# A change to a kernel

A Trainium2 kernel in Tile. Each change is traced through the code before it is run; then its result is given, and at the end why.

## The inputs

From the reference program:

~~~python
D_MODEL = 2048
BATCH = 1
SEQ = 256
DEPTH = 2
CHUNK = 64
Q_BLOCK = 128
N_MIXERS = 2
CONV_WIDTH = 31
N_HEADS = 16
QK_NOPE_DIM = 128
QK_ROPE_DIM = 64
V_HEAD_DIM = 128
Q_LORA_RANK = 512
KV_LORA_RANK = 512
D_FF = 4 * D_MODEL
ROPE_THETA = 10000.0
NORM_EPS = 1e-6
LN_EPS = 1e-5
N_CONV_LAYERS = (DEPTH + 1) // 2
N_MLA_LAYERS = DEPTH // 2
kernel_name = "hybrid_conformer_conv_mla_sqrelu_trunk"
_drawn_inputs = setup_inputs
def setup_inputs(seed: int = 0) -> dict:
    key = jax.random.key(seed)
    ks = iter(jax.random.split(key, 32))
    f32 = jnp.float32
    def dense(shape, fan_in):
        return jax.random.normal(next(ks), shape, f32) * (fan_in ** -0.5)
    def gain(shape):
        return 1.0 + 0.02 * jax.random.normal(next(ks), shape, f32)
    def bias(shape):
        return 0.02 * jax.random.normal(next(ks), shape, f32)
    Nc, Nm, D = N_CONV_LAYERS, N_MLA_LAYERS, D_MODEL
    x = jax.random.normal(next(ks), (BATCH, SEQ, D), f32)
    positions = jnp.broadcast_to(jnp.arange(SEQ, dtype=jnp.int32)[None, :], (BATCH, SEQ))
    return {
        "x": x,
        "positions": positions,
        "norm_mixer_g": gain((DEPTH, D)),
        "norm_mlp_g": gain((DEPTH, D)),
        "conv_w_pw1": dense((Nc, D, 2 * D), D),
        "conv_b_pw1": bias((Nc, 2 * D)),
        "conv_w_dw": dense((Nc, CONV_WIDTH, D), CONV_WIDTH),
        "conv_b_dw": bias((Nc, D)),
        "conv_ln_g": gain((Nc, D)),
        "conv_ln_b": bias((Nc, D)),
        "conv_w_pw2": dense((Nc, D, D), D),
        "conv_b_pw2": bias((Nc, D)),
        "mla_w_in": dense((Nm, D, Q_LORA_RANK + KV_LORA_RANK + QK_ROPE_DIM), D),
        "mla_q_norm_g": gain((Nm, Q_LORA_RANK)),
        "mla_kv_norm_g": gain((Nm, KV_LORA_RANK)),
        "mla_w_q_up": dense((Nm, Q_LORA_RANK, N_HEADS * (QK_NOPE_DIM + QK_ROPE_DIM)), Q_LORA_RANK),
        "mla_w_kv_up": dense((Nm, KV_LORA_RANK, N_HEADS * (QK_NOPE_DIM + V_HEAD_DIM)), KV_LORA_RANK),
        "mla_w_o": dense((Nm, N_HEADS * V_HEAD_DIM, D), N_HEADS * V_HEAD_DIM),
        "mlp_w1": dense((DEPTH, D, D_FF), D),
        "mlp_w2": dense((DEPTH, D_FF, D), D_FF),
        "final_norm_g": gain((D,)),
    }
def setup_inputs(seed=0):
    import zlib
    import numpy as np
    out = dict(_drawn_inputs(seed))
    spreads = {}
    factors = {'norm_mixer_g': 4.019,
     'conv_b_pw1': 4.105,
     'conv_ln_g': 3.94,
     'conv_ln_b': 4.626,
     'conv_b_pw2': 2.671,
     'mla_q_norm_g': 8.0,
     'mla_kv_norm_g': 8.0,
     'final_norm_g': 2.905}
    for name, (base, spread) in spreads.items():
        noise = np.random.default_rng([zlib.crc32(name.encode()), seed]).standard_normal(out[name].shape)
        drawn = base * np.exp(spread * noise) if base else spread * noise
        out[name] = __import__('jax').numpy.asarray(drawn.astype(out[name].dtype))
    for name, factor in factors.items():
        out[name] = (out[name] * factor).astype(out[name].dtype)
    return out
~~~

## The kernel

This version passes the check below. Parts that the changes do not touch are left out, as marked.

~~~python
import math
from contextlib import ExitStack
from fractions import Fraction
import concourse.bass as bass
import concourse.tile as tile
from concourse import mybir
from concourse._compat import with_exitstack
from concourse.masks import make_identity
F32 = mybir.dt.float32
F32R = mybir.dt.float32r
BF16 = mybir.dt.bfloat16
I32 = mybir.dt.int32
# ... lines 13 to 15 left out
P = 128
D = 2048
KC = D // P
T = 2
S = T * P
FF = 4 * D
NB = 512
NNB = D // NB
W = 31
PAD = W - 1
H = 16
DN = 128
# ... lines 28 to 32 left out
PARTS = 4
PAD_CONST = 24
PAD_VECS = 16
PAD_SMALL = 8
PAD_RIGHT = 40
PAD_XT = 16
PAD_ASIDE = 16
PAD_KV = 48
PAD_STATS = 48
PAD_O = 16
WB = 6
LOOK = WB // 2 - 1
LAST_PE = 18
BUT_ONE_PE = 8
SIDE = 2
LAST_SIDE = (3, 6, 6)
JOIN = 14
LEAD = 7
# ... lines 51 to 60 stand in the diff
EPS = 1e-6
LN_EPS = 1e-5
SCALE = (DN + DR) ** -0.5
NEG = -1.0e30
TWO_PI = 2.0 * math.pi
def two_pi_parts(n, bits=6):
    rest = Fraction("6.283185307179586476925286766559005768394338798750")
    parts, lsb = [], Fraction(1, 8)
    for _ in range(n):
        q = (rest // lsb) * lsb
        parts.append(float(q))
        rest -= q
        lsb /= 1 << bits
    return parts
PI_PARTS = two_pi_parts(9)
@with_exitstack
def trunk_kernel(
# ... lines 78 to 97 left out
    mlp_w1: bass.AP,
    mlp_w2: bass.AP,
# ... lines 100 to 102 left out
):
# ... lines 104 to 107 left out
    wpool = ctx.enter_context(tc.tile_pool(name="wpool", bufs=2))
    small = ctx.enter_context(tc.tile_pool(name="small", bufs=1))
    psum, psum_cx = {}, [ExitStack()]
    def repool(name, **banks):
        psum_cx[0].close()
        psum_cx[0] = ExitStack()
        psum.clear()
        for kind, n in banks.items():
            psum[kind] = psum_cx[0].enter_context(tc.tile_pool(name=kind + name, bufs=n, space=PSUM, reuse_waits="tile"))
# ... lines 117 to 123 left out
    def nm(s):
        uid[0] += 1
        return f"{s}_{uid[0]}"
    def acc_tile():
        return psum["acc"].tile([P, NB], F32, tag="acc", name=nm("acc"))
    def tr_tile():
        return psum["tr"].tile([P, NB], F32, tag="tr", name=nm("tr")) if "tr" in psum else acc_tile()
    def load(srcs, nj, pool=None):
        shape = [P, nj, sum(src.shape[-1] for src in srcs)]
        if pool is None:
            raw = wpool.tile(shape, F32, tag="raw", name=nm("raw"), bufs=3)
        else:
            raw = pool.tile(shape, F32, tag="more", name=nm("raw"), bufs=1)
        at = 0
        for src in srcs:
            nc.sync.dma_start(raw[:, :, at : at + src.shape[-1]], src)
            at += src.shape[-1]
        return raw
    def split_half(raw, h, eng):
        _, nj, cols = raw.shape
        js = slice(h * nj // 2, (h + 1) * nj // 2)
        hi = wpool.tile([P, nj // 2, cols], F32R, tag="hi", name=nm("hi"), bufs=WB)
        lo = wpool.tile([P, nj // 2, cols], F32R, tag="lo", name=nm("lo"), bufs=WB)
        nc.scalar.activation(hi, raw[:, js, :], AF.Copy)
        eng.tensor_tensor(lo, raw[:, js, :], hi.bitcast(F32), op=ALU.subtract)
        return hi, lo
    def split(raw, eng):
        half = raw.shape[1] // 2
        parts = [split_half(raw, h, eng) for h in range(2)]
# ... lines 153 to 158 left out
    def rows(w, k0, nk, c0, n):
        return w[k0 * P : (k0 + nk) * P, c0 : c0 + n].rearrange(
            "(j p) n -> p j n", p=P
        )
# ... lines 163 to 166 left out
    def hi_part(ps, hi, scale=1.0):
        nc.scalar.activation(hi, ps, AF.Copy, scale=scale)
    def lo_part(ps, hi, lo, scale=None):
        if scale is None:
# ... lines 171 to 175 left out
    def rsqrt(ms, n, eps, name):
# ... lines 177 to 179 left out
        nc.vector.tensor_scalar(v, ms, scalar1=eps, scalar2=None, op0=ALU.add)
# ... lines 181 to 184 left out
        nc.vector.scalar_tensor_tensor(out=y, in0=t, scalar=1.5, in1=y, op0=ALU.add, op1=ALU.mult)
# ... lines 186 to 189 left out
    def keep_warm(src, n):
        pt = acc_tile()
        for i in range(n):
            nc.tensor.transpose(pt[:, i % 4 * P : (i % 4 + 1) * P], src, ident)
    def rms_rstd(ssq, n_parts, dim, name):
        ms = small.tile([P, T], F32, tag=f"ms{name}", name=nm("ms"))
        if n_parts > 1:
            nc.vector.tensor_reduce(ms, ssq, axis=AX.X, op=ALU.add)
# ... lines 198 to 201 left out
    def to_T(src, k0, hi, lo, gain, pt=None):
        pt = pt if pt is not None else tr_tile()
        for j in range(2):
            for t in range(T):
                nc.tensor.transpose(
                    pt[:, j * S + t * P : j * S + (t + 1) * P],
                    src[:, t, (k0 + j) * P : (k0 + j + 1) * P],
# ... lines 209 to 216 left out
    xs = main.tile([P, T, D], F32, name="xs")
    for h in range(2):
        for t in range(T):
            (nc.sync, nc.scalar)[t].dma_start(
                xs[:, t, h * (D // 2) : (h + 1) * (D // 2)],
                x[0, t * P : (t + 1) * P, h * (D // 2) : (h + 1) * (D // 2)],
# ... lines 223 to 229 left out
        at = 0
# ... lines 231 to 238 left out
        at = 0
# ... lines 240 to 242 left out
    n_vecs, n_vecs2 = (sum(r for _, r in v) for v in (vec_rows, vec_rows2))
# ... lines 244 to 249 left out
    def right_pool(name, bufs):
        xt_cx[0].close()
        xt_cx[0] = ExitStack()
        return xt_cx[0].enter_context(tc.tile_pool(name=name, bufs=bufs, side="right", reuse_waits="tile"))
    ctx.callback(lambda: xt_cx[0].close())
    def open_xt(name, pad=0):
        pool = right_pool(name, 1)
        xt[:] = [
            pool.tile([P, KC // NNB, 2 * S], F32R, name=nm("xt")) for _ in range(NNB)
# ... lines 259 to 261 left out
    xh = lambda k: xt[k // 4][:, k % 4, :S]
# ... lines 263 to 265 left out
    xh_kt = lambda k, t: xh(k)[:, t * P : (t + 1) * P]
    xl_kt = lambda k, t: xl(k)[:, t * P : (t + 1) * P]
    def residual_stage(last, gain, r_scale=None):
        ssq = small.tile([P, T, NNB], F32, tag="ssq", name=nm("ssq"), bufs=2) if last else None
        def add(n, ps, t):
            sl = slice(n * NB, (n + 1) * NB)
            if r_scale is None:
                nc.vector.tensor_tensor(xs[:, t, sl], ps[t], xs[:, t, sl], op=ALU.add)
            else:
                nc.vector.scalar_tensor_tensor(
                    out=xs[:, t, sl], in0=ps[t], scalar=r_scale[:, t : t + 1], in1=xs[:, t, sl],
                    op0=ALU.mult, op1=ALU.add,
                )
        def prepare(n, only=None):
            sl = slice(n * NB, (n + 1) * NB)
            if last:
                if gain is not None:
                    for j in range(2):
                        to_T(xs, 4 * n + 2 * j, xh, xl, gain)
                for t in range(T) if only is None else [only]:
                    nc.scalar.activation(spare[-1](), xs[:, t, sl], AF.Square, accum_out=ssq[:, t, n : n + 1])
        return ssq, add, prepare
    def product_A(w, k_lo, nk, hi, lo, add, prepare, blocks=range(NNB), due=(), finish=None, before=None):
        due = list(due)
        for n in blocks:
            ps = [acc_tile() for _ in range(T)]
            n_end = 3 if finish is not None and n == blocks[-1] else 0
# ... lines 293 to 297 left out
            for u in range(nk // 4):
                wjs.append(load_split([rows(w, k_lo + 4 * u, 4, n * NB, NB)], 4))
# ... lines 300 to 304 left out
                while due:
                    prepare(due.pop(0))
                if u == 0 and n_end:
                    before()
            if n_end:
                for t in range(T):
                    for u in range(nk // 4 - n_end, nk // 4):
                        products(u, t)
                    add(n, ps, t)
                    prepare(n, t)
                    finish(t)
            else:
                for t in range(T):
                    add(n, ps, t)
                due.append(n)
        while due:
            prepare(due.pop(0))
    NPAIR = FF // P // PARTS // 2
    A11, A22, A12, S3, S1, S2, S4 = range(7)
    class Unit:
# ... lines 325 to 332 stand in the diff
        return [hi, lo]
    def split_into(parts, src):
        nc.scalar.activation(parts[0], src, AF.Copy)
        nc.vector.tensor_tensor(parts[1], src, parts[0].bitcast(F32), op=ALU.subtract)
    def stream(chunks, todo, blocked, pool):
        units = list(dict.fromkeys(unit for unit, _ in chunks))
        raws, parts, homes = {}, {}, {}
        def start(home):
            if len(raws) < len(units):
                unit = units[len(raws)]
                homes[unit] = home
                raws[unit] = load([unit.src], unit.nj, home)
        done = [0]
        def next_step():
            if todo and (todo[0] not in blocked or blocked[todo[0]]()):
                todo.pop(0)()
        def prep():
            n = done[0]
            if n == len(chunks):
                return
# ... lines 353 to 363 stand in the diff
            start(home)
        for n, (unit, c) in enumerate(chunks):
            chunk = unit.chunks[c]
            while done[0] < min(n + WB, len(chunks)):
                for _ in range(2 if len(todo) > 4 else 1):
                    next_step()
                prep()
            if done[0] == len(chunks):
                for fn in todo[: 2 if n < len(chunks) - 1 else None]:
                    todo.remove(fn)
                    fn()
            chunk.run(parts[unit])
            if chunk.now is not None:
                chunk.now()
            todo += chunk.after
        while todo:
            todo.pop(0)()
# ... lines 381 to 387 stand in the diff
            return first_tiles.pop("f", None) or mp.tile([P, 8, P], F32, tag="W", name=nm("W"), bufs=1)
        def up_units(hs, q, p, extra):
            sevens = SEVENS[layer][q]
# ... lines 391 to 396 stand in the diff
                        split_into(parts[h], raw[:, 8 * h : 8 * h + 8, :])
                    def run(parts):
                        if not ps:
# ... lines 400 to 411 stand in the diff
                    def out():
                        if b == 0:
                            held["u"] = u_tile()
                        nc.scalar.activation(held["u"][:, b, :], ps[0], AF.Relu)
# ... lines 416 to 422 stand in the diff
                n_s[0] += 1
# ... lines 424 to 429 stand in the diff
                    nc.scalar.activation(v, v, AF.Square)
                    held["src"], shape = v, [P, 2, S]
                held["hl"] = [mp.tile(shape, F32R, tag="s" + c, name=nm("s" + c), bufs=N_S) for c in "hl"]
            def forms():
                if p in sevens:
                    f = held["f"]
                    nc.vector.tensor_tensor(
                        f[:, 4:6, :], f[:, 0:1, :].broadcast_to([P, 2, P]), f[:, 1:3, :], op=ALU.subtract
                    )
                    nc.vector.tensor_tensor(f[:, 6, :], f[:, 1, :], f[:, 5, :], op=ALU.subtract)
                    nc.vector.tensor_tensor(f[:, 7, :], f[:, 3, :], f[:, 6, :], op=ALU.subtract)
# ... lines 441 to 446 stand in the diff
            sevens = SEVENS[layer][q]
            last_seven = max(sevens)
            last_plain = max((p for p in range(NPAIR) if p not in sevens), default=None)
            last = q == PARTS - 1
            if last and not made_stage:
                made_stage.append(residual_stage(True, next_gain, r2))
            nssq, _, prepare = made_stage[0] if last else (None, None, None)
            na, nb = 2 * n2, 2 * n2 + 1
            ends = (1, nb), (1, na), (0, nb), (0, na)
            banks, seen = held
            outs = {(1, nb): "P2", (1, na): "Q3", (0, nb): "P4", (0, na): "Q0"}
            tail = last and n2 == NNB // 2 - 1 and finish is not None
            kept, kept_uv = [], []
            def xs_add(n, src, t):
                sl = slice(n * NB, (n + 1) * NB)
                nc.vector.scalar_tensor_tensor(
                    out=xs[:, t, sl], in0=src, scalar=r2[:, t : t + 1], in1=xs[:, t, sl], op0=ALU.mult, op1=ALU.add
                )
            def mm(name, sh, sl, mh, ml, stop):
# ... lines 466 to 468 left out
                seen.add(name)
            def plain(p, k, part, n, t):
                gh, gl = (a[:, k, t * P : (t + 1) * P] for a in hs[p])
                bs = n - na
                mm(outs[t, n], gh, gl, part[0][:, bs, :], part[1][:, bs, :], (last or (t, n) == (0, na)) and p == last_plain and k == 1)
            def early():
# ... lines 475 to 478 left out
                def second():
                    xs_add(nb, banks["P1"], 1)
# ... lines 481 to 484 left out
                def fourth():
                    sums_left.clear()
                    xs_add(na, u, 1)
                    xs_add(na, v, 0)
                return [first, second, third, fourth]
            def end():
                if not last:
                    xs_add(na, banks.pop("Q0"), 0)
                    seen.remove("Q0")
                    return
                for t, n in ((0, nb), (1, nb), (1, na), (0, na)):
                    xs_add(n, banks[outs[t, n]], t)
                pre.extend((prepare, n) for n in (na, nb))
            def finale():
                before(nssq)
                for t in range(T):
                    for n in (nb, na):
                        for p, parts in kept:
                            for k in range(2):
                                plain(p, k, parts[k], n, t)
# ... lines 505 to 507 left out
            def next_prepare():
                if pre:
                    fn, n = pre.pop(0)
                    fn(n)
            def plain_unit(p):
                def chunk(k):
                    def prep(raw, parts):
                        parts[k] = hi_lo(2)
                        split_into(parts[k], raw[:, k, :].rearrange("p (b n) -> p b n", b=2))
                    def run(parts):
                        if tail and p >= NPAIR - 3:
                            if k == 0:
                                kept.append((p, parts))
                            if p == last_plain and k == 1:
                                finale()
                            return
                        for t, n in ends:
                            plain(p, k, parts[k], n, t)
                    after = []
                    if p == NPAIR - 2 and last and n2 == NNB // 2 - 1:
                        after = [next_prepare]
                    if k == 1 and p == last_plain and not tail:
# ... lines 530 to 537 stand in the diff
                    def fn(parts):
                        for name, f, key, i in names:
                            part = parts[key]
                            mm(name, *gh_gl(f), part[0][:, i, :], part[1][:, i, :],
# ... lines 542 to 547 stand in the diff
                def close_two():
                    for t, n in ((1, nb), (1, na)):
                        xs_add(n, banks[outs[t, n]], t)
                def close_four():
                    while todo and last:
                        todo.pop(0)()
                    first, *others = early()
                    if not last:
                        xs_add(nb, banks["P4"], 0)
# ... lines 557 to 584 stand in the diff
                    ),
                    Chunk(t13, run([("Q5", S1, "t13", 0), ("Q7", S3, "t13", 1)])),
                    Chunk(
                        t24, run([("Q6", S2, "t24", 0), ("P4", A22, "t24", 1)]),
                        now=(close_four if closing else leave if not last and n2 == q % 2 else None),
                    ),
# ... lines 591 to 598 stand in the diff
        with ExitStack() as cx:
            mp = cx.enter_context(tc.tile_pool(name=f"mp{layer}", bufs=1, reuse_waits="tile"))
            todo, chunks = [], []
            mp.tile([P, PAD_ASIDE], F32, name="pad_aside")
            aside = mp.tile([P, S], F32R, name="aside")
            mp.tile([P, 64 - PAD_ASIDE], F32, name="pad_aside2")
            spare.append(lambda: mp.tile([P, 2, NB], F32, tag="W", name=nm("W"), bufs=1)[:, 0, :])
            def norm():
                r = rms_rstd(ssq, NNB, D, "n")
# ... lines 608 to 643 stand in the diff
        cv = cx.enter_context(tc.tile_pool(name="cv", bufs=1, reuse_waits="tile"))
        cv2 = cx.enter_context(tc.tile_pool(name="cv2", bufs=2, reuse_waits="tile"))
        squares_to = cv.tile([P, NB], F32, name="squares_to")
        spare.append(lambda: squares_to)
        vecs_cv = cv.tile([P, n_vecs - 4 * KC], F32, name="vecs_cv")
        vecs2_cv = cv.tile([P, 2 * KC], F32, name="vecs2_cv")
        b_pw1 = vecs_cv[:, 0 : 2 * KC]
        b_dw = vecs_cv[:, 2 * KC : 3 * KC]
        ln_g = vecs2_cv[:, 0:KC]
        ln_b = vecs2_cv[:, KC : 2 * KC]
        g_q = vecs2[:, 0 : QR // P]
        g_kv = vecs2[:, QR // P :]
        NW = W * KC // 4
        w_dw = cv.tile([P, W * KC], F32, name="w_dw")
        vecs_rows = stage_rows(cv, vec_rows, nc.scalar)
        xn = cv.tile([P, T, D], F32, tag="tok", name="xn")
        b2 = cv.tile([P, D], F32, name="b2")
        cn = cv.tile([P, T, D], F32, tag="tok", name="cn")
# ... lines 662 to 665 left out
        UC = 2
        NU = UC * KC
        raws, wjs = {}, {}
        def conv_load(n):
            if n < NU:
                c, k = n // UC, n % UC * 8
                raws[n] = load(
                    [rows(conv_w_pw1[0], k, 8, c * P, P), rows(conv_w_pw1[0], k, 8, D + c * P, P)], 8
                )
            elif n < NU + KC // 2:
                raws[n] = load([rows(conv_w_pw2[0], 2 * (n - NU), 2, 0, 2 * NB)], 2)
        def conv_half(n, h):
            if n < NU + KC // 2:
                wjs[n, h] = split_half(raws[n], h, nc.gpsimd if 0 < n + h and (n, h) < (NU + 1, 1) else nc.vector)
# ... lines 680 to 682 left out
        def conv_w(n, j):
            half = raws[n].shape[1] // 2
            hi, lo = wjs[n, j // half]
            return hi[:, j % half, :], lo[:, j % half, :]
        def conv_mm(c, k0, nk=4):
            for k in range(k0, k0 + nk):
                wh, wl = conv_w(UC * c + k // 8, k % 8)
                for b in range(2):
                    bs = slice(b * P, (b + 1) * P)
                    o = pss[c][b][:, :S]
                    nc.tensor.matmul(o, wh[:, bs], xh(k), start=k == 0, stop=False)
                    nc.tensor.matmul(o, wh[:, bs], xl(k), start=False, stop=False)
                    nc.tensor.matmul(o, wl[:, bs], xh(k), start=False, stop=k == KC - 1)
# ... lines 696 to 699 left out
        def sum_tile():
            return psum["sum"].tile([P, NB], F32, tag="sum", name=nm("sum"))
# ... lines 702 to 705 left out
        def glu(c):
# ... lines 707 to 709 left out
            va, ga = pss.pop(c)
            nc.scalar.activation(sg, ga[:, :S], AF.Sigmoid, bias=b_pw1[:, KC + c : KC + c + 1])
            if c == KC - 1:
                nc.vector.scalar_tensor_tensor(
                    out=ub[:, PAD:], in0=va[:, :S], scalar=b_pw1[:, c : c + 1], in1=sg, op0=ALU.add, op1=ALU.mult
# ... lines 715 to 719 left out
        def product(c, w):
            pr = cv2.tile([P, S], F32, tag="tp", name=nm("tp"), bufs=sum(LAST_SIDE))
            nc.scalar.activation(pr, ubs[c][:, w : w + S], AF.Copy, scale=tap(c, w))
            return pr
        def diag(c, w):
# ... lines 725 to 729 left out
            nc.scalar.activation(dg, ident, AF.Copy, scale=tap(c, w))
# ... lines 731 to 733 left out
        def last_products(w0, w1):
            for w in range(w0, w1):
# ... lines 736 to 738 left out
        def but_one_products():
            but_one_sum.append(acc_tile()[:, :S])
# ... lines 741 to 745 left out
        def start_sum(c):
# ... lines 747 to 753 left out
            else:
                pcs[c] = acc_tile()[:, :S]
                o = sum_tile()[:, :S]
                last_sum.append(o)
# ... lines 758 to 763 left out
        def side_sum(c):
            ps = sides[c]
            step = 1
            while step < len(ps):
                for i in range(0, len(ps) - step, 2 * step):
                    nc.gpsimd.tensor_tensor(ps[i], ps[i], ps[i + step], op=ALU.add)
                step *= 2
        def dve_tap(c):
            w = left[c].pop(0)
            out = pcs[c]
            if w is None:
                nc.vector.tensor_tensor(out, out, sides[c][0], op=ALU.add)
                return
            if c == KC - 1 and w == LAST_PE + n_side(c):
                nc.vector.tensor_scalar(
                    out, ubs[c][:, w : w + S], scalar1=tap(c, w), scalar2=b_dw[:, c : c + 1],
                    op0=ALU.mult, op1=ALU.add,
                )
                return
            if not left[c]:
                if c >= KC - 2:
                    half = cv2.tile([P, S], F32, tag="half", name=nm("half"), bufs=1)
                    nc.vector.scalar_tensor_tensor(
                        out=half, in0=ubs[c][:, w : w + S], scalar=tap(c, w), in1=out, op0=ALU.mult, op1=ALU.add
                    )
                    nc.vector.tensor_tensor(ca_part(c), (last_sum if c == KC - 1 else but_one_sum)[0], half, op=ALU.add)
                    return
                out = ca_part(c)
            nc.vector.scalar_tensor_tensor(
                out=out, in0=ubs[c][:, w : w + S], scalar=tap(c, w), in1=pcs[c], op0=ALU.mult, op1=ALU.add
            )
        def dve_taps(c, fill):
            n, last = 0, turns.get("last")
            lead = 0 if c in (0, KC - 1) else LEAD
            while sum(len(v) for v in left.values()) > rest(c):
# ... lines 799 to 801 left out
                if ready[-1] == KC - 1 and len(left[KC - 1]) == 1 and len(ready) > 1:
                    ready.pop()
                k = next((k for k in ready[:2] if k != last), None)
                if fill and (k is None or n >= FILL_AT[c == KC - 1]):
                    fill.pop(0)()
                if k is None:
                    k = ready[0]
                if c == KC - 1 and k == c and len(left[c]) == 1:
                    while fill:
                        fill.pop(0)()
# ... lines 812 to 818 left out
                last = turns["last"] = k
                n += 1
            while fill:
                fill.pop(0)()
# ... lines 823 to 831 left out
        def ln_stats(c):
            fill = []
            if c % 2 == 1:
                ct = cts[c // 2]
                for t in range(T):
                    fill.append(
                        lambda t=t: nc.vector.bn_stats(stats[:, t, c // 2, :], ct[:, t * S : (t + 1) * S])
                    )
                fill.append(lambda: nc.scalar.activation(
                    cn[:, :, (c - 1) * P : (c + 1) * P], ct.rearrange("p (t n) -> p t n", t=T), AF.Copy
                ))
            return fill
# ... lines 844 to 846 left out
        for i in range(4):
            w_rows.append(cv.tile([P, P], F32, tag="stage", name=nm("stage"), bufs=6))
# ... lines 849 to 853 left out
        with tc.manual_schedule():
            warm(AF.Sqrt)
            xst = cv.tile([P, NNB, 6], F32, name="xst")
# ... lines 857 to 859 left out
            for h in range(2):
                hs = slice(h * D // 2, (h + 1) * D // 2)
                nc.scalar.activation(xn[:, 1, hs], xs[:, 1, hs], AF.Square, accum_out=xsq[:, h : h + 1])
            for n in range(NNB):
                nc.vector.bn_stats(xst[:, n, :], xs[:, 0, n * NB : (n + 1) * NB])
            turn((vecs, vecs_cv), vecs_rows)
            keep_warm(xs[:, 1, D - P :], N_WARM)
            nc.vector.bn_aggr(xmv, xst.rearrange("p a b -> p (a b)"))
            nc.vector.tensor_tensor(ms0[:, 0:1], xmv[:, 0:1], xmv[:, 0:1], op=ALU.mult)
            nc.vector.tensor_tensor(ms0[:, 0:1], ms0[:, 0:1], xmv[:, 1:2], op=ALU.add)
            nc.vector.tensor_scalar(
                ms0[:, 1:2], xsq[:, 0:1], scalar1=xsq[:, 1:2], scalar2=1.0 / D, op0=ALU.add, op1=ALU.mult
            )
            r0 = rsqrt(ms0, T, EPS, "n")
            def norm0(n):
                for t in range(T):
                    nc.vector.tensor_scalar(
                        xn[:, t, n * NB : (n + 1) * NB], xs[:, t, n * NB : (n + 1) * NB],
                        scalar1=r0[:, t : t + 1], scalar2=None, op0=ALU.mult,
                    )
            def turn0(n):
                for j in range(2):
                    pt = acc_tile() if n == 2 else sum_tile() if n == 1 or j == 1 else None
                    to_T(xn, 4 * n + 2 * j, xh, xl, g_mix[0], pt)
            for n in range(NNB):
# ... lines 885 to 890 left out
            pss[0] = [acc_tile() for _ in range(2)]
# ... lines 892 to 906 left out
            for c in range(1, KC + 1):
# ... lines 908 to 912 left out
                fill = ln_stats(c - 4 if c < KC else KC - 3) if c > 3 else []
                fill, copies = fill[:T], fill[T:]
                if c < KC:
                    pss[c] = [acc_tile() for _ in range(2)]
# ... lines 917 to 919 left out
                if c < KC:
                    conv_half(n + 1, 1)
                    dve_taps(c - 1, fill)
# ... lines 923 to 928 left out
                else:
# ... lines 930 to 934 left out
                    dve_taps(c - 1, fill)
# ... lines 936 to 938 left out
                if c < KC:
                    conv_mm(c, 8)
                    if c > KC - 4:
                        dgs.extend(diag(KC - 1, w) for w in range(len(dgs), min(len(dgs) + 8, LAST_PE)))
# ... lines 943 to 992 left out
            for m in range(NP):
# ... lines 994 to 997 left out
                for j in range(2):
# ... lines 999 to 1001 left out
                    wh, wl = conv_w(NU + m, j)
# ... lines 1003 to 1014 left out
        ssq, add, prepare = residual_stage(True, g_mlp[0])
# ... lines 1016 to 1020 left out
    with tc.tile_pool(name="rt", bufs=1, reuse_waits="tile") as rt:
# ... lines 1022 to 1030 left out
        MAGIC = 1.5 * 2.0**23
# ... lines 1032 to 1035 left out
        def turns(dst, src, unit):
            nc.vector.tensor_scalar(
                dst, src, scalar1=1.0 / (TWO_PI * unit), scalar2=MAGIC, op0=ALU.mult, op1=ALU.add
# ... lines 1039 to 1071 left out
    with ExitStack() as cx:
        at = cx.enter_context(tc.tile_pool(name="at", bufs=1, reuse_waits="tile"))
# ... lines 1074 to 1087 left out
        HG = 4
# ... lines 1089 to 1093 left out
        units, pieces = [], {}
        def unit(key, srcs, shape):
# ... lines 1096 to 1104 left out
        def q_units(g):
            hs = slice(g * HG, (g + 1) * HG)
# ... lines 1107 to 1121 left out
        raws, parts = {}, {}
        def u_load(n):
            if n < len(units):
                srcs, shape = units[n]
                raw = raws[n] = wpool.tile(shape, F32, tag="raw", name=nm("raw"), bufs=3)
# ... lines 1127 to 1150 left out
        at.tile([P, PAD_KV], F32, name="pad_kv")
# ... lines 1152 to 1192 left out
        def kv_piece(g, i, c):
# ... lines 1194 to 1200 left out
            if c < 2:
                o = po[:, :S]
                ns = slice(c * (DN + DV), c * (DN + DV) + DN)
                for j in range(NJ):
                    wh, wl = w_at(key, j)
# ... lines 1206 to 1209 left out
            else:
# ... lines 1211 to 1213 left out
                for j in range(NJ):
                    wh, wl = (a.rearrange("p (h n) -> p h n", h=2)[:, :, DN:] for a in w_at(key, j))
                    mm3(o, kvh[:, j, ts], kvl[:, j, ts], wh, wl, j == 0, j == NJ - 1)
                nc.vector.tensor_copy(vvs[g][:, t, 2 * i * DV : 2 * (i + 1) * DV], po[:, : 2 * DV])
        def qn_piece(g, i):
# ... lines 1219 to 1225 left out
            for j in range(NJ):
                wh, wl = w_at(key, j)
                nc.tensor.matmul(o, wh[:, ns], qh[:, j, :], start=j == 0, stop=False)
                nc.tensor.matmul(o, wh[:, ns], ql[:, j, :], start=False, stop=False)
                nc.tensor.matmul(o, wl[:, ns], qh[:, j, :], start=False, stop=j == NJ - 1)
            in_parts(o, qTs[g], i)
        def qp_piece(g, t):
# ... lines 1233 to 1236 left out
            for j in range(NJ):
                wh, wl = w_at(key, j)
                mm3(o, qh[:, j, ts], ql[:, j, ts], wh, wl, j == 0, j == NJ - 1)
            qr = scratch[:, t * HG * DR : (t + 1) * HG * DR].rearrange("p (h n) -> p h n", h=HG)
            nc.scalar.activation(qr, o.rearrange("p (h n) -> p h n", h=HG), AF.Copy)
# ... lines 1242 to 1244 left out
            later.append([4 if g == 0 else 3, lambda: qp_parts(qp, hl)])
# ... lines 1246 to 1257 left out
        def qp_turn(g, m):
# ... lines 1259 to 1268 left out
            hs = slice(2 * m, 2 * m + 2)
            o = pt.rearrange("p (i n) -> p i n", i=2)
            nc.scalar.activation(qpAs[g][:, hs, :], o, AF.Copy)
            nc.scalar.activation(qpB[g % 2][:DR, hs, :], o[:DR], AF.Copy)
# ... lines 1273 to 1304 left out
        def weights(h):
            pr, zs = prs[h], zss.pop(h)
# ... lines 1307 to 1310 left out
        def weights_turn(h):
            pr = prs.pop(h)
# ... lines 1313 to 1316 left out
            nc.scalar.activation(pT, pt[:, : 3 * P], AF.Copy)
        def values(h):
            g, i = divmod(h, HG)
            pT = pTs.pop(h)
# ... lines 1321 to 1329 left out
        def o_piece(k):
            m, j = divmod(k, 2)
            if k == 0:
                ps_o.extend([[acc_tile() for _ in range(T)] for _ in range(2)])
            start_unit(("o", m), j)
            wh, wl = w_at(("o", m), j)
            for b in range(2):
                bs = slice(b * NB, (b + 1) * NB)
                for t in range(T):
                    mm3(ps_o[b][t], oh_kt(k, t), ol_kt(k, t), wh[:, bs], wl[:, bs], k == 0, k == H - 1)
        with tc.manual_schedule():
# ... lines 1341 to 1347 left out
            ps = [[acc_tile() for _ in range(2)] for _ in range(T)]
            for k in range(KC):
# ... lines 1350 to 1352 left out
                if k in (4, 8):
                    due.pop(0)()
                if k == KC - 4:
                    r = rms_rstd(ssq, NNB, D, "n")
                wh, wl = w_at(("kv", u), j)
                for t in range(T):
                    for i in range(2):
                        ns = slice(i * NKV, (i + 1) * NKV)
                        mm3(ps[t][i][:, :NKV], xh_kt(k, t), xl_kt(k, t), wh[:, ns], wl[:, ns], k == 0, k == KC - 1)
            for t in range(T):
                for i in range(2):
                    nc.scalar.activation(
                        ckv[:, t, i * NKV : (i + 1) * NKV], ps[t][i][:, :NKV], AF.Copy, scale=r[:, t : t + 1]
                    )
            ps = [acc_tile() for _ in range(T)]
            for k in range(KC):
# ... lines 1369 to 1372 left out
                wh, wl = w_at(("q", u), j)
                for t in range(T):
                    mm3(ps[t], xh_kt(k, t), xl_kt(k, t), wh, wl, k == 0, k == KC - 1)
                if k == 0:
                    sq = squares(ckv, KR)
                if k == 3:
                    normed(ckv, KR, sq)
                    kps = []
                    for t in range(T):
# ... lines 1382 to 1387 left out
                        kps.append(hhl.rearrange("p a b -> p (a b)").bitcast(F32))
# ... lines 1389 to 1392 left out
                if k == 13:
# ... lines 1394 to 1397 left out
                    nc.scalar.activation(kpA, pt[:, :S], AF.Copy)
                    nc.scalar.activation(kpB[:DR, :], pt[:DR, S:], AF.Copy)
            cq = at.tile([P, T, QR], F32, tag="cx", name="cq")
            for t in range(T):
                nc.scalar.activation(cq[:, t, :], ps[t], AF.Copy, scale=r[:, t : t + 1])
            sq = squares(cq, QR)
            gp.append(right_pool("gp", 2))
# ... lines 1405 to 1428 left out
            for g in range(NG):
                for i in range(HG):
                    h = g * HG + i
                    n = -(-len(work) // (HG - i))
                    todo, work = work[:n], work[n:]
                    scores(h)
                    piece(todo.pop(0))
                    prefetch(1)
                    piece(todo.pop(0))
# ... lines 1438 to 1445 left out
                    for w in todo:
# ... lines 1447 to 1461 left out
        ssq, add, prepare = residual_stage(True, g_mlp[1])
        for b in range(2):
            for t in range(T):
                add(b, ps_o[b], t)
        product_A(mla_w_o[0], 0, H, oh_kt, ol_kt, add, prepare, range(2, NNB), range(2))
    fin = {}
    def load_gain():
        fp = right_pool("fin", 1)
        fin["g"] = gf = fp.tile([P, D], F32, name="gf")
        nc.scalar.dma_start(gf, final_norm_g.rearrange("(a n) -> a n", a=1).partition_broadcast(P))
    def gained(t, n):
        sl = slice(n * NB, (n + 1) * NB)
        nc.vector.tensor_tensor(xs[:, t, sl], xs[:, t, sl], fin["g"][:, sl], op=ALU.mult)
    def finish(ssq, t):
# ... lines 1476 to 1479 left out
        n = NNB - 1
        nc.vector.scalar_tensor_tensor(
            out=part[t], in0=ssq[:, t, n : n + 1], scalar=1.0 / D, in1=part[t], op0=ALU.mult, op1=ALU.add
        )
        n = NNB - 2
        nc.vector.tensor_scalar(v, ssq[:, t, n : n + 1], scalar1=1.0 / D, scalar2=part[t], op0=ALU.mult, op1=ALU.add)
# ... lines 1486 to 1488 left out
        nc.vector.tensor_scalar(q, q, scalar1=-0.5, scalar2=1.5, op0=ALU.mult, op1=ALU.add)
        nc.vector.tensor_tensor(y, y, q, op=ALU.mult)
        for n in range(NNB):
            ob = xs[:, t, n * NB : (n + 1) * NB]
            if n >= NNB // 2:
                nc.vector.scalar_tensor_tensor(
                    out=ob, in0=ob, scalar=y, in1=fin["g"][:, n * NB : (n + 1) * NB], op0=ALU.mult, op1=ALU.mult
                )
            else:
                nc.scalar.activation(ob, ob, AF.Copy, scale=y)
            nc.sync.dma_start(out[0, t * P : (t + 1) * P, n * NB : (n + 1) * NB], ob)
    part = []
    def before(ssq):
        for t in range(T):
            m = small.tile([P, 1], F32, tag="msp", name=nm("msp"), bufs=2)
            nc.vector.tensor_reduce(m, ssq[:, t, : NNB // 2], axis=AX.X, op=ALU.add)
            nc.vector.tensor_scalar(m, m, scalar1=1.0 / D, scalar2=EPS, op0=ALU.mult, op1=ALU.add)
            part.append(m)
            for n in range(NNB // 2):
                gained(t, n)
    mlp(1, ssq, None, finish, before, load_gain)
_INS = [
    "x", "positions", "norm_mixer_g", "norm_mlp_g", "conv_w_pw1", "conv_b_pw1", "conv_w_dw", "conv_b_dw",
    "conv_ln_g", "conv_ln_b", "conv_w_pw2", "conv_b_pw2", "mla_w_in", "mla_q_norm_g", "mla_kv_norm_g",
    "mla_w_q_up", "mla_w_kv_up", "mla_w_o", "mlp_w1", "mlp_w2", "final_norm_g",
]
def kernel(**inputs):
    import numpy as np
    import concourse.bacc as bacc
    from concourse.bass_utils import run_bass_kernel_spmd
# ... lines 1519 to 1524 stand in the diff
        args.append(nc.dram_tensor(f"in_{name}", a.shape, mybir.dt.from_np(a.dtype), kind="ExternalInput").ap())
    args.append(nc.dram_tensor("out_0", (1, S, D), F32, kind="ExternalOutput").ap())
    with tile.TileContext(nc) as tc:
        trunk_kernel(tc, *args)
    r = run_bass_kernel_spmd(nc, [arrays], core_ids=[0])
    return r.results[0]["out_0"]
~~~

## The check

Each version is built for the chip and then run in the instruction-level simulator with its race detector on. The run must end, and the outputs must be finite and agree with the reference within bounds. A version can fail by a data race, a semaphore race, a deadlock, NaN or inf, wrong values, a read of memory that it has not written, or a refusal by the build. The simulator fills memory that was never written with NaN and refuses most reads of bytes that still belong to an earlier tile. Tile gives a tile its slot at its first write; tiles of one tag take their slots in the order in which the code first writes them, while other ready work may be reordered; a deadlock over slots is found when the kernel is built.

## Change 1, to the kernel above

~~~diff
--- before.py
+++ after.py
@@ -51,10 +51,9 @@
 REST = (16, 18, 22)
 LAST_REST = (20, 16, 0)
 FILL_AT = (5, 15)
-ORDERS = "ST" * 8, "TS" * 8
-N_S, N_U = 10, 4
-SEVENS = tuple((tuple(range(8)),) * 3 + (last,) for last in ((0, 2, 4), (0, 2)))
-MADE = tuple((range(8),) * 3 + (last,) for last in ((0, 2, 1, 3, 4, 5, 6, 7),) * 2)
+AHEAD = 10
+N_S, N_U = 9, 3
+SEVENS = tuple((tuple(range(8)),) * 3 + (last,) for last in ((0, 1, 2, 4), (0, 2, 4)))
 N_WARM = 14
 N_WARM_LN = (4, 20, 6)
 TOKENS_AT = 3
@@ -325,8 +324,8 @@
         def __init__(self, src, nj, chunks):
             self.src, self.nj, self.chunks = src, nj, chunks
     class Chunk:
-        def __init__(self, prep, run, after=(), now=None, ahead=None):
-            self.prep, self.run, self.after, self.now, self.ahead = prep, run, after, now, ahead
+        def __init__(self, prep, run, after=(), now=None):
+            self.prep, self.run, self.after, self.now = prep, run, after, now
     def hi_lo(n):
         hi = wpool.tile([P, n, NB], F32R, tag="hi", name=nm("hi"), bufs=WB)
         lo = wpool.tile([P, n, NB], F32R, tag="lo", name=nm("lo"), bufs=WB)
@@ -353,11 +352,6 @@
             done[0] += 1
             unit, c = chunks[n]
             unit.chunks[c].prep(raws[unit], parts.setdefault(unit, {}))
-            if done[0] < len(chunks):
-                unit, c = chunks[done[0]]
-                if unit.chunks[c].ahead is not None:
-                    unit.chunks[c].ahead(raws[unit])
-                unit, c = chunks[n]
             if c == unit.last_read:
                 start(homes[unit])
         for home in (None, None, None, pool):
@@ -381,7 +375,7 @@
     def mlp(layer, ssq, next_gain, finish=None, before=None, last_w1=None):
         w1, w2 = mlp_w1[layer], mlp_w2[layer]
         r2 = small.tile([P, T], F32, tag="r2", name=nm("r2"), bufs=2)
-        made_stage, pre, first_tiles, blocked, n_s, sums_left = [], [], {}, {}, [0], []
+        made_stage, pre, first_tiles, blocked, n_s, sums_left, fills, open_f = [], [], {}, {}, [0], [], [], []
         def u_tile():
             return first_tiles.pop("u", None) or mp.tile([P, 2, S], F32, tag="U", name=nm("U"), bufs=N_U)
         def f_tile():
@@ -391,6 +385,7 @@
             held = {}
             def up_unit(b):
                 ps = []
+                follows = (q * NPAIR + p) * 2 + b > AHEAD
                 def chunk(h):
                     def prep(raw, parts):
                         parts[h] = [a.rearrange("p a (j n) -> p (a j) n", n=P) for a in hi_lo(2)]
@@ -400,12 +395,12 @@
                             ps.append(acc_tile()[:, :S])
                         wh, wl = parts.pop(h)
                         o = ps[0]
-                        xh_k = lambda k: xh(k) if k or (q, p, b) == (0, MADE[layer][0][0], 0) else aside
+                        xh_k = lambda k: aside if k == 0 and follows else xh(k)
                         for low in (h, 1 - h):
                             for j in range(8):
                                 k = 8 * h + j
                                 if low:
-                                    nc.tensor.matmul(o, wl[:, j, :], xh_k(k), start=False, stop=False)
+                                    nc.tensor.matmul(o, wl[:, j, :], xh(k), start=False, stop=False)
                                 else:
                                     nc.tensor.matmul(o, wh[:, j, :], xh_k(k), start=k == 0, stop=False)
                                     nc.tensor.matmul(o, wh[:, j, :], xl(k), start=False, stop=k == KC - 1)
@@ -416,7 +411,8 @@
                     if h == 0:
                         return Chunk(prep, run)
                     return Chunk(prep, run, [square, forms, part] + extra if b == 1 else [], now=out)
-                unit = Unit(rows(w1, 0, KC, ((q * NPAIR + p) * 2 + b) * P, P), KC, [chunk(h) for h in range(2)])
+                src = w1[(q * NPAIR + p) * 2 + b].rearrange("p (k n) -> p k n", n=P)
+                unit = Unit(src, KC, [chunk(h) for h in range(2)])
                 unit.last_read = 1
                 return unit
             def square():
@@ -424,6 +420,7 @@
                 v = held["u"]
                 if p in sevens:
                     held["f"] = f = f_tile()
+                    open_f.append(f)
                     nc.scalar.activation(f[:, 0:4, :].rearrange("p (b t) n -> p b (t n)", b=2), v, AF.Square)
                     held["src"], shape = f[:, 1:8, :], [P, 7, P]
                 else:
@@ -441,6 +438,7 @@
             def part():
                 hs[p] = held["hl"]
                 split_into(hs[p], held["src"])
+                open_f.clear()
             blocked[square] = lambda: n_s[0] < N_S and not (p in sevens and sums_left)
             return [up_unit(b) for b in range(2)]
         def down_units(hs, q, n2, held, final):
@@ -530,8 +528,8 @@
                         return Chunk(prep, run, now=end)
                     return Chunk(prep, run, after)
                 return [chunk(k) for k in range(2)], 1
-            def seven_unit(p):
-                x, tt = [], []
+            def seven_unit(p, src):
+                tt = []
                 gh_gl = lambda f: (a[:, f, :] for a in hs[p])
                 closing = final and p == last_seven
                 def run(names):
@@ -542,6 +540,8 @@
                                closing and (not last or name in ("P1", "Q5", "Q6", "Q7")))
                     return fn
                 def close_one():
+                    while open_f:
+                        todo.pop(0)()
                     sums_left.append(n2)
                     kept_uv.append(mp.tile([P, 2, NB], F32, tag="W", name=nm("W"), bufs=1))
                     nc.scalar.activation(kept_uv[0][:, 0, :], banks["P1"], AF.Copy)
@@ -557,28 +557,30 @@
                     todo[:0] = [first, *others]
                 def leave():
                     n_s[0] -= 1
-                def sums(raw):
-                    x.append(raw.rearrange("p j (b n) -> p (j b) n", b=2))
-                    tt.extend(mp.tile([P, 2, NB], F32, tag=c, name=nm(c), bufs=1) for c in ("T", "V"))
-                    nc.vector.tensor_tensor(
-                        tt[0], x[0][:, 0:1, :].broadcast_to([P, 2, NB]), x[0][:, 1:3, :], op=ALU.add
-                    )
+                def fill():
+                    tt.append(mp.tile([P, 2, NB], F32, tag="T", name=nm("T"), bufs=2))
+                    nc.gpsimd.dma_start(tt[0], src[:, 0:1, :].broadcast_to([P, 2, NB]))
+                    nc.gpsimd.dma_start(tt[0], src[:, 1:3, :], accum_op=ALU.add)
+                fills.append(fill)
                 def one(raw, parts):
                     parts["one"] = hi_lo(1)
-                    split_into(parts["one"], x[0][:, 1:2, :])
-                    nc.vector.tensor_tensor(tt[1][:, 0, :], tt[0][:, 0, :], x[0][:, 2, :], op=ALU.add)
+                    tt.append(mp.tile([P, 2, NB], F32, tag="V", name=nm("V"), bufs=1))
+                    split_into(parts["one"], raw[:, 0:1, :])
+                    nc.vector.tensor_tensor(tt[1][:, 0, :], tt[0][:, 0, :], raw[:, 1, :], op=ALU.add)
                 def two(raw, parts):
                     parts["two"] = hi_lo(2)
-                    split_into(parts["two"], x[0][:, 2:4, :])
-                    nc.vector.tensor_tensor(tt[1][:, 1, :], tt[1][:, 0, :], x[0][:, 3, :], op=ALU.add)
+                    split_into(parts["two"], raw[:, 1:3, :])
+                    nc.vector.tensor_tensor(tt[1][:, 1, :], tt[1][:, 0, :], raw[:, 2, :], op=ALU.add)
                 def t13(raw, parts):
                     parts["t13"] = hi_lo(2)
                     split_into(parts["t13"], tt[0])
+                    if fills:
+                        fills.pop(0)()
                 def t24(raw, parts):
                     parts["t24"] = hi_lo(2)
                     split_into(parts["t24"], tt[1])
                 return [
-                    Chunk(one, run([("P1", A11, "one", 0)]), now=close_one if closing else None, ahead=sums),
+                    Chunk(one, run([("P1", A11, "one", 0)]), now=close_one if closing else None),
                     Chunk(
                         two, run([("Q3", S4, "two", 0), ("P2", A12, "two", 1)]),
                         now=close_two if closing and not last else None,
@@ -591,8 +593,13 @@
                 ], 1
             made = []
             for p in range(NPAIR):
-                chunks, last_read = seven_unit(p) if p in sevens else plain_unit(p)
-                unit = Unit(rows(w2, 2 * (q * NPAIR + p), 2, na * NB, 2 * NB), 2, chunks)
+                src = w2[q * NPAIR + p, n2]
+                if p in sevens:
+                    chunks, last_read = seven_unit(p, src.rearrange("p (i n) -> p i n", n=NB))
+                    unit = Unit(src[:, NB:].rearrange("p (i n) -> p i n", n=NB), 3, chunks)
+                else:
+                    chunks, last_read = plain_unit(p)
+                    unit = Unit(src.rearrange("p (j n) -> p j n", j=2), 2, chunks)
                 unit.last_read = last_read
                 made.append(unit)
             return made
@@ -608,36 +615,35 @@
                 nc.vector.tensor_tensor(r2, r, r, op=ALU.mult)
             def put(unit, cs=None):
                 chunks.extend((unit, c) for c in (range(len(unit.chunks)) if cs is None else cs))
-            def ups(hs, q):
-                end = norm if q == 0 else last_w1 if q == PARTS - 1 else None
-                return [
-                    unit for p in MADE[layer][q]
-                    for unit in up_units(hs, q, p, [end] if p == MADE[layer][q][-1] and end is not None else [])
-                ]
-            hs, run = {}, ({}, set())
-            for unit in ups(hs, 0):
-                put(unit)
+            extras = {
+                (0, 1): [lambda: second_copy()],
+                (0, AHEAD // 2 - 1): [norm],
+                (PARTS - 1, NPAIR - 1): [last_w1] if last_w1 is not None else [],
+            }
+            def second_copy():
+                nc.scalar.activation(aside, xh(0).bitcast(F32), AF.Copy)
+            hs = [{} for _ in range(PARTS)]
+            tiles = [
+                unit for q in range(PARTS) for p in range(NPAIR)
+                for unit in up_units(hs[q], q, p, extras.get((q, p), []))
+            ]
+            pairs, run = [], ({}, set())
             for q in range(PARTS):
-                now, hs = hs, {}
-                more = ups(hs, q + 1) if q < PARTS - 1 else []
                 for n2 in ((0, 1) if q % 2 else (1, 0)):
                     final = q == PARTS - 1 or n2 == 1 - q % 2
-                    units = down_units(now, q, n2, run, final)
-                    sevens = [p for p in SEVENS[layer][q]]
-                    plain = [p for p in range(NPAIR) if p not in sevens]
-                    if more:
-                        for c in ORDERS[not final]:
-                            put(more.pop(0) if c == "T" else units[(sevens if c == "S" else plain).pop(0)])
-                        if not final:
-                            assert not more and not sevens and not plain
-                    else:
-                        for unit in units:
-                            put(unit)
+                    pairs += down_units(hs[q], q, n2, run, final)
                     if final:
                         run = ({}, set())
+            for _ in range(AHEAD):
+                put(tiles.pop(0))
+            while pairs:
+                if tiles:
+                    put(tiles.pop(0))
+                put(pairs.pop(0))
             with tc.manual_schedule():
-                nc.scalar.activation(aside, xh(0).bitcast(F32), AF.Copy)
                 first_tiles.update(u=u_tile(), f=f_tile())
+                for _ in range(2):
+                    fills.pop(0)()
                 stream(chunks, todo, blocked, mp)
             return made_stage[0][0], [lambda fn=fn, n=n: fn(n) for fn, n in pre]
     with ExitStack() as cx:
@@ -1519,6 +1525,11 @@
     nc = bacc.Bacc("TRN2", target_bir_lowering=False, num_devices=1, dynamic_dma_scratch_size=1024)
     arrays, args = {}, []
     given = {name: np.ascontiguousarray(inputs[name]) for name in _INS}
+    w1, w2 = given["mlp_w1"], given["mlp_w2"]
+    w1 = w1.reshape(2, KC, P, FF // P, P).transpose(0, 3, 2, 1, 4)
+    w2 = w2.reshape(2, FF // P // 2, 2, P, NNB // 2, 2, NB).transpose(0, 1, 4, 3, 2, 5, 6)
+    given["mlp_w1"] = np.ascontiguousarray(w1).reshape(2, FF // P, P, D)
+    given["mlp_w2"] = np.ascontiguousarray(w2).reshape(2, FF // P // 2, NNB // 2, P, 4 * NB)
     given["inv_freq"] = (10000.0 ** (-np.arange(0, DR, 2, dtype=np.float64) / DR)).astype(np.float32)[None, :]
     for name, a in given.items():
         arrays[f"in_{name}"] = a
~~~

### Trace

1. Hunks in order.
 - Constants: `ORDERS`/`MADE` go; `AHEAD = 10`; `N_S` 10 to 9, `N_U` 4 to 3; last-part sevens become (0,1,2,4) and (0,2,4).
 - `Chunk`: loses `ahead`; `prep` loses its call.
 - `mlp`: gains the lists `fills`, `open_f`.
 - `up_unit`: `follows` selects `aside` for k=0 in late units; low products read `xh`; `src` comes from a packed `w1`.
 - `square`/`part`: fill and clear `open_f`.
 - `seven_unit`: T sums are made by two gpsimd DMAs into tag "T" (bufs 2); V is made in `one`; raw holds 3 blocks instead of 4; `close_one` drains open f work.
 - `down_units`: packed `w2` sources.
 - Order: 10 up units, then one up unit and one down unit alternately, across all parts. PSUM tag "acc" is touched by this order.
 - Host: `mlp_w1`, `mlp_w2` repacked.

2. Packed w1. The host makes (2, KC, P, 64, P) into (2, 64, P, KC, P), flattened to (2, 64, P, 2048). `w1[u].rearrange("p (k n) -> p k n", n=P)` gives element (p,k,n) = row k*128+p, column u*128+n, exactly the old `rows`. Shape [P,16,128] suits `load` and `raw[:, 8*h : 8*h+8, :]`. It closes.

3. Packed w2. (2,32,2,P,2,2,NB) transposed by (0,1,4,3,2,5,6) is (layer, pair, n2, p, j, b, n). Block index is 2j+b, as in the removed "p j (b n) -> p (j b) n". Old blocks 1, 2, 3 are raw 0, 1, 2: `raw[:, 0:1, :]`, `raw[:, 1:3, :]`, `raw[:, 2, :]`. The V additions use old blocks 2 and 3 through raw 1 and 2. Plain units take "p (j n)", j=2, giving [P,2,1024]. Values agree.

4. Are the accumulating DMAs legal, and ordered? The Trainium skill allows accumulation only on the GpSimd queue, and `nc.gpsimd.dma_start(..., accum_op=ALU.add)` is there. Its warning is that two DMAs on one queue are not ordered, so the second needs a wait on the first. Both name `tt[0]`; Tile's tracking of write-after-write puts that wait in. The source broadcast repeats only a source. The destination is F32 like the source, so no cast. It closes on the tracked tile.

5. Fill order. Two fills precede the stream; unit i's `t13` splits `tt[0]` and then issues the fill of seven i+2. With bufs=2 that fill takes seven i's slot, whose readers (`one`, then `t13`'s split) are already issued. `fills` is appended in the construction order of `pairs`, which is stream order. `tt[0]` is appended before `one` appends V, so `tt[1]` is V. Good.

6. Space. T grows by 4096 B per partition. One fewer pair of "s" tiles gives back 2*7*128*4 = 7168 B and one fewer U tile 2*256*4 = 2048 B. The net is 5120 B less.

7. `aside`. Its writer is `second_copy`, queued after `part` of pair (0,1), thus after up unit 3. The first reader is unit 11 (`> AHEAD`). Eight units pass in between, each with chances for `next_step`. Units 0 to 10 read `xh(0)`. It closes.

8. Does `n_s` block a needed pair? Pair N finishes its up units at step 2N-9. Pair 8 comes at step 7 with n_s=8, which passes 9. Pair 9 comes at step 9, after down unit 8 ran `leave`: n_s=8. Pair 16 at step 23: 16 made, 8 left, 8 <9. Pair 17 at step 25: unit 24 left one, again 8. Pair 15 is made at step 21 and needed at down 23. Pair 31 is made at step 53 and needed at 55. `leave` is attached when `n2 == q % 2`, and `closing` needs n2 == 1 - q%2 in those parts, so no `leave` is lost. It closes.

9. Tag "W", bufs=1, shared by f, `kept_uv` and the `spare` tile that `prepare` takes. `while open_f: todo.pop(0)()` finishes `forms` and `part` before `kept_uv` is made, and `sums_left` blocks further sevens' squares until `fourth`. Plain squares take no W. It closes.

10. PSUM banks. A seven accumulates P1; Q3, P2; Q5, Q7; Q6, P4: seven outputs, live across the units of a run. A plain unit writes P2, Q3, P4 and additionally Q0 through `outs[(0, na)]`. Each is a full [P, NB] F32 output, one 2 KiB bank; the skill gives 8 banks. An up unit takes `acc_tile()` too. So sevens plus an up unit need 8, and sevens plus Q0 need 8. The lines of `mm` that create the tiles are left out, but seven separate running sums plus Q0, all read later under separate names, need separate banks.

11. Can Q0 and an up unit now be live together? In the old order q=3 had `more = []`, so every up unit ended before any plain unit, since parts 0 to 2 hold only sevens. In the new order 54 up units remain after the first ten, so steps 0 to 53 each put one. Down units of q=3 start at step 48, with n2=0 first, continuing q=2's n2=0 run, whose seven banks are live.

12. Layer 0, sevens (0,1,2,4): step 48 up 58, down p=0; step 49 up 59, p=1; step 50 up 60, p=2; step 51 up 61, down p=3, plain. Q0 opens there: P1, P2, Q3, P4, Q5, Q6, Q7, Q0 are all eight banks. Step 52 puts up 62 before down p=4. Its first matmul needs a ninth bank.

13. What could free one? `close_one` copies P1 only in the run of p=4's first chunk (`last_seven` = 4), and Q5 to Q7 are read later still. Those reads need p=4's matmuls, which stand behind up 62's on TensorE. The skill states that matmuls start and complete in program order. `end` reads Q0 only at `last_plain` = 7. Up 62 therefore waits for a release that lies behind it: a cycle.

14. Could scheduling move the matmuls? The stream is inside `tc.manual_schedule()`, and tiles of one tag are first written in code order. Layer 1, (0,2,4), is worse: Q0 opens at step 49 with up units 60 to 63 still to come.

15. Weighing. The layouts, the DMA sums, `aside` and the slot counters hold. The first fault is nine live banks at step 52 of layer 0's MLP, on every schedule; it would show as a slot deadlock when the kernel is built. The reservation is the unprinted `mm` body and the `repool` counts, yet no count above eight exists. The forecast is a deadlock.

Verdict before the run: it deadlocks (chance of passing: 13 in 100).

### Result

The version deadlocked.

~~~text
DeadlockException: Deadlock detected!
Tile acc_1600_10361 (needed by I-10362, InstMatmult from kernel.py::405) is waiting for a slot of tag 'acc' of pool 'accm' (bufs=8); all of that tag's slots are held by acc_1380_9115, acc_1384_9127, acc_1385_9131, acc_1389_9142, acc_1390_9146, acc_1394_9157, acc_1395_9161, acc_1594_10332.
Tile hi_1601_10386 (needed by I-10388, InstActivation from kernel.py::334) is waiting for a slot of tag 'hi' of pool 'wpool' (bufs=6); all of that tag's slots are held by hi_1580_10241, hi_1582_10251, hi_1586_10282, hi_1591_10316, hi_1595_10336, hi_1598_10357.
Tile raw_1606_10420 (needed by I-10421, InstDMACopy from kernel.py::138) is waiting for a slot of tag 'raw' of pool 'wpool' (bufs=3); all of that tag's slots are held by raw_1574_10214, raw_1579_10233, raw_1584_10255.
Tile T_1634_10591 (needed by I-10592, InstDMACopy from kernel.py::562) is waiting for a slot of tag 'T' of pool 'mp0' (bufs=2); all of that tag's slots are held by T_1565_10142, T_1597_10340.
If the tiles on a line above must be live at the same time, raise bufs= for their tag or give some of them another tag.
  line 1538, in kernel: with tile.TileContext(nc) as tc:
~~~

## Trying a fix

Step 12 holds: `acc_1600_10361` at line 405 is up unit 62's accumulator; the eight listed `acc` holders are seven running outputs plus Q0. Closing every seven before any plain pair opens Q0 supplies the bank, with the seven counts and the alternation kept. Layer 1 needs it too.

~~~diff
--- before.py
+++ after.py
@@ -54,5 +54,5 @@
 AHEAD = 10
 N_S, N_U = 9, 3
-SEVENS = tuple((tuple(range(8)),) * 3 + (last,) for last in ((0, 1, 2, 4), (0, 2, 4)))
+SEVENS = tuple((tuple(range(8)),) * 3 + (last,) for last in ((0, 1, 2, 3), (0, 1, 2)))
 N_WARM = 14
 N_WARM_LN = (4, 20, 6)
~~~

In layer 0 the last seven closes at step 51, before up 62. Up 62 takes the eighth bank and returns it before Q0 opens; `first` to `fourth` are issued within the next four chunks, before up 63. Layer 1 closes at step 50 with the same spacing. Sizes and slot counts stay. What remains is the likely content of the unprinted closing sums, and a fault in the accumulating DMAs that the deadlock hid. Chance of passing: 77 in 100.

The patched version passed the check.

The pass confirms that ending the sevens before the first plain unit of part 3 clears the reported slot deadlock in layer 0, and that the build meets none in layer 1. The patched version was not run on a chip. The patch cures the fault for the check. It keeps the seven counts, `AHEAD` and the alternation of up and down units, and gives up only the plain units set between sevens. The forecast leaned on partly unprinted closing sums. No run tested layer 1's tuple alone.

## Why change 1 failed

The rule is that a unit which asks for a bank while all eight are held needs a release that does not itself wait for that unit; the eight slots stand in the message, and what waits for what follows from the code's order. Before the change, `(0, 2, 4)` was safe because part 3 had no up units left (`more = []`), so Q0 could take the eighth bank with no up unit behind it asking for a ninth.

On a chip. The build stops while the instructions are being ordered, so no program exists and nothing reaches a chip.

The trace in hindsight. Steps 10 to 13 decided it and hold, with 11 and 12 placing the ninth bank at up 62, before down p=4 in layer 0. The counts hold on recount: 64 − 10 = 54 up units, part 3 from down 48, plain p=3 at down 51, and 4096 − 7168 − 2048 = −5120 bytes in step 6.

Step 10 inferred one bank for each of the eight names, since the body of `mm` is left out, and the bank count rested on the unprinted `repool` call. The message's `bufs=8` and its eight holders bear both out. The second fault named in step 14, layer 1 with `(0, 2, 4)`, was not run, because the build stopped in layer 0. The patched version does not have it. Its pass also agrees with the conclusions of steps 2 to 9, in the simulator.

To carry over. When units that each need a PSUM slot are interleaved further into a phase with long-lived sums, count the live slots at every unit in issue order, including a sum first opened by another kind of unit. Where a request finds every slot held, check that some release it can wait for does not depend on work that stands behind the request.
